# A change to a kernel

A Trainium2 kernel in raw Bass. Each change is traced through the code before it is run; then its result is given, and at the end why.

## The inputs

From the reference program:

~~~python
D_MODEL = 1024
BATCH = 1
SEQ = 512
DEPTH = 2
N_MEM = 256
EPS = 1e-6
MLA_HEADS = 8
MLA_Q_RANK = 384
MLA_KV_RANK = 256
MLA_NOPE = 64
MLA_ROPE = 32
MLA_V = 64
ROPE_BASE = 10000.0
Q_BLOCK = 128
HG_HEADS = 4
HG_KEY = 128
HG_VAL = 128
HG_CHUNK = 64
HG_KW = HG_HEADS * HG_KEY
HG_VW = HG_HEADS * HG_VAL
GM_GROUPS = 4
GM_GROUP_CH = 128
GM_CHUNK = 128
GM_WIDTH = GM_GROUPS * GM_GROUP_CH
X_HEADS = 4
X_HEAD_DIM = D_MODEL // X_HEADS
D_FF = -(-8 * D_MODEL // (3 * 256)) * 256
IN_SIZES = (MLA_Q_RANK, MLA_KV_RANK, MLA_ROPE,
            HG_KW, HG_KW, HG_VW, HG_VW,
            2 * GM_WIDTH,
            3 * D_MODEL)
IN_WIDTH = sum(IN_SIZES)
kernel_name = "hybrid_mla_hgrn2_gmlp_block"
_drawn_inputs = setup_inputs
def setup_inputs(seed: int = 0) -> dict:
    key = jax.random.key(seed)
    ks = iter(jax.random.split(key, 40))
    f32 = jnp.float32
    def w(shape, fan_in):
        return jax.random.normal(next(ks), shape, f32) * fan_in ** -0.5
    def gain(shape):
        return 1.0 + 0.05 * jax.random.normal(next(ks), shape, f32)
    L = DEPTH
    x = jax.random.normal(next(ks), (BATCH, SEQ, D_MODEL), f32)
    mem = jax.random.normal(next(ks), (BATCH, N_MEM, D_MODEL), f32)
    offset = jax.random.randint(next(ks), (BATCH, 1), 0, 1024, dtype=jnp.int32)
    positions = offset + jnp.arange(SEQ, dtype=jnp.int32)[None, :]
    return {
        "x": x, "mem": mem, "positions": positions,
        "mix_norm": gain((L, D_MODEL)),
        "w_in": w((L, D_MODEL, IN_WIDTH), D_MODEL),
        "mla_q_norm": gain((L, MLA_Q_RANK)),
        "mla_w_uq": w((L, MLA_Q_RANK, MLA_HEADS * (MLA_NOPE + MLA_ROPE)), MLA_Q_RANK),
        "mla_kv_norm": gain((L, MLA_KV_RANK)),
        "mla_w_ukv": w((L, MLA_KV_RANK, MLA_HEADS * (MLA_NOPE + MLA_V)), MLA_KV_RANK),
        "hg_lower_bounds": 0.5 * jax.random.normal(next(ks), (L, HG_KW), f32),
        "hg_head_norm": gain((L, HG_VAL)),
        "gm_ln_g": gain((L, GM_WIDTH)),
        "gm_ln_b": 0.02 * jax.random.normal(next(ks), (L, GM_WIDTH), f32),
        "gm_w_s": w((L, GM_GROUPS, GM_CHUNK, GM_CHUNK), GM_CHUNK),
        "gm_b_s": 1.0 + 0.02 * jax.random.normal(next(ks), (L, GM_GROUPS, GM_CHUNK), f32),
        "w_branch_a": w((L, MLA_HEADS * MLA_V, D_MODEL), MLA_HEADS * MLA_V),
        "w_branch_b": w((L, HG_VW, D_MODEL), HG_VW),
        "w_branch_c": w((L, GM_WIDTH, D_MODEL), GM_WIDTH),
        "w_mix_out": w((L, D_MODEL, D_MODEL), D_MODEL),
        "xa_norm": gain((L, D_MODEL)),
        "mem_norm": gain((L, D_MODEL)),
        "xa_w_q": w((L, D_MODEL, D_MODEL), D_MODEL),
        "xa_w_kv": w((L, D_MODEL, 2 * D_MODEL), D_MODEL),
        "xa_w_o": w((L, D_MODEL, D_MODEL), D_MODEL),
        "ffn_norm": gain((L, D_MODEL)),
        "ffn_w_in": w((L, D_MODEL, 2 * D_FF), D_MODEL),
        "ffn_w_out": w((L, D_FF, D_MODEL), D_FF),
        "final_norm": gain((D_MODEL,)),
    }
def setup_inputs(seed=0):
    import zlib
    import numpy as np
    out = dict(_drawn_inputs(seed))
    spreads = {}
    factors = {'mla_q_norm': 8.0,
     'mla_kv_norm': 6.441,
     'hg_lower_bounds': 12.187,
     'gm_ln_g': 3.35,
     'gm_ln_b': 8.0,
     'gm_b_s': 6.175,
     'xa_norm': 8.0,
     'mem_norm': 5.479}
    for name, (base, spread) in spreads.items():
        noise = np.random.default_rng([zlib.crc32(name.encode()), seed]).standard_normal(out[name].shape)
        drawn = base * np.exp(spread * noise) if base else spread * noise
        out[name] = __import__('jax').numpy.asarray(drawn.astype(out[name].dtype))
    for name, factor in factors.items():
        out[name] = (out[name] * factor).astype(out[name].dtype)
    return out
~~~

## The kernel

This version passes the check below. Parts that the changes do not touch are left out, as marked.

~~~python
from contextlib import ExitStack
import numpy as np
import concourse.bass as bass
from concourse import mybir
F32 = mybir.dt.float32
F32R = mybir.dt.float32r
BF16 = mybir.dt.bfloat16
I32 = mybir.dt.int32
ALU = mybir.AluOpType
ACT = mybir.ActivationFunctionType
AX = mybir.AxisListType
P = 128
DM, T, L, NM = 1024, 512, 2, 256
EPS = 1e-6
KT = DM // P
TT = T // P
QR, KVR, NOPE, ROPE, VD, HA = 384, 256, 64, 32, 64, 8
HG, CH = 4, 32
NCH = T // CH
XH, XD = 4, 256
FF = 2816
FT = FF // P
O_CQ, O_CKV = 0, QR
O_KR = O_CKV + KVR
O_HQ = O_KR + ROPE
O_HF, O_HI, O_HG = O_HQ + 512, O_HQ + 1024, O_HQ + 1536
O_GU = O_HQ + 2048
O_GV = O_GU + 512
O_GATE = O_GV + 512
NEG = -1e30
VECS = [("mix_norm", 8, L), ("final_norm", 8, 1), ("xa_norm", 8, L), ("mem_norm", 8, L), ("ffn_norm", 8, L), ("mla_q_norm", 3, L),
        ("mla_kv_norm", 2, L), ("hg_head_norm", 1, L), ("gm_ln_g", 4, L), ("gm_ln_b", 4, L),
        ("hg_lower_bounds", 4, L)]
VROW, VCUR, VN = {}, {}, {}
# ... lines 35 to 39 left out
VROWS, VCOLS = _r, _c
LEVELS = [16, 8, 4, 2, 1]
NL = len(LEVELS)
CUM, SUF = NL, NL + 1
C_ID, C_TRI, C_IDB, C_NEGB, C_SEG = 0, P, 2 * P, 5 * P // 2, 3 * P
C_MASK = C_SEG
C_FREQ = C_MASK + (NL + 1) * CH
CCOLS = C_FREQ + 2
TABLES = 4
# ... lines 49 to 54 left out
    for c0, v in ((C_IDB, np.eye(P)), (C_NEGB, np.where(i[None, :] > i[:, None], NEG, 0.0))):
# ... lines 56 to 65 left out
PART_OF = [(3,), (0, 1), (2,)]
PARTS = 3 * HA // 4
def part(s):
    return s // 3, PART_OF[s % 3]
def key_blocks(blocks):
    return [(kb, [i for i in blocks if i >= kb]) for kb in range(max(blocks) + 1)]
# ... lines 72 to 104 left out
PLAN = plan()
READERS_PLAN = list(PLAN)
# ... lines 107 to 109 left out
UNITS = [s[1:] for s in PLAN if s[0] == "u"]
UNIT_AT = {s: n for n, s in enumerate(UNITS)}
NU = len(UNITS)
FO_KT = [8, 8, 6]
GATES = [u for u in UNITS if u[0][:5] == "gate_"]
GATE_AT = {u: i for i, u in enumerate(GATES)}
Y_OF = [("y_" + u[0][-1], u[1]) for u in GATES]
NS, NR = 4, 3
LEFT_OUT = UNIT_AT[("y_b", 3)]
PLACE = [n + (n >= LEFT_OUT) for n in range(NU)]
assert (NU + 1) % NS == 0 and (NU + 1) % NR == 0
def user(place):
    return place - (place >= LEFT_OUT)
def freed(n):
    places = [PLACE[n] + NS] + ([PLACE[n] + 1 + NS] if PLACE[n] + 1 == LEFT_OUT else [])
    return [user(q) for q in places if q != LEFT_OUT and user(q) < NU]
TOKEN_MAJOR = ("gv", "hi")
PRODUCTS = {"qn": 2, "qr": 2, "kn": 4, "v": TT}
TRANSFERS = {"qn": QR // P, "qr": QR // P, "kn": KVR // P, "v": KVR // P}
def last_of(name, j):
    return ("u", name, j * PRODUCTS[name] + PRODUCTS[name] - 1) if name in PRODUCTS else ("u", name, j)
# ... lines 131 to 146 left out
def build(nc, a, out, known):
# ... lines 148 to 151 left out
    with ExitStack() as ctx:
        sems = {}
        def sem(name):
            if name not in sems:
                sems[name] = ctx.enter_context(nc.semaphore(name))
            return sems[name]
        for e in ("tensor", "vector", "scalar", "gpsimd"):
            sem(e + "_done")
        def did(engine, *step):
            count[engine] = count.get(engine, 0) + 1
            counted["mark"][step] = (engine, phase[0], count[engine])
            return sem(engine + "_done"), 1
        def after(l, *step):
            engine, of, n = mark.get(step, ("tensor", "before", 1))
            s = sem(engine + "_done")
            if of == "before":
                return s, n
            b, t = base.get(engine, 1), total.get(engine, 1)
            if of == "after":
                return s, b + L * t + n
            if phase[0] == "after":
                return s, b + (L - 1) * t + n
            return s, l * t + (b + n)
        def own(l, engine):
            n = count.get(engine, 0)
            s = sem(engine + "_done")
            if phase[0] == "before":
                return s, n
            b, t = base.get(engine, 1), total.get(engine, 1)
            return (s, l * t + (b + n)) if phase[0] == "layer" else (s, b + L * t + n)
        def before(l, *step):
            engine, _, n = mark.get(step, ("tensor", "before", 1))
            b, t = base.get(engine, 1), total.get(engine, 1)
            return sem(engine + "_done"), l * t + max(b + n - t, 1)
        def earlier(l, engine):
            b, t = base.get(engine, 1), total.get(engine, 1)
            return sem(engine + "_done"), l * t + b
        def starts(engine):
            phase[0] = "before"
            count[engine] = 0
        def layers(engine):
            counted["base"][engine] = count[engine]
            phase[0] = "layer"
            count[engine] = 0
        def ends(engine):
            counted["total"][engine] = count[engine]
            phase[0] = "after"
            count[engine] = 0
        TILE = 2048
        start = (nc.sbuf_base + 31) // 32 * 32
        def at(name, tile, shape, dt=F32):
            return nc.alloc_sbuf_tensor_at(name, shape, dt, offset=start + int(tile * TILE))
        xT = at("xT", 0, [P, KT, T])
# ... lines 205 to 213 left out
        ones = at("ones", 52, [P, P])
# ... lines 215 to 230 left out
        RA, RB, RC = B0 + 8, B0 + 16, B0 + 24
        gate = at("gate", RC, [P, 2, T])
        ytmp = at("ytmp", RC + 2, [P, T])
        sqs = at("sqs", RC + 3, [P, T])
        sq = at("sq", RC + 4, [P, 2, T])
# ... lines 236 to 239 left out
        W = RC + 8
# ... lines 241 to 312 left out
        otok = at("otok", W, [P, TT, DM])
        PS = ctx.enter_context(nc.psum_tensor("PS", [P, 8, 512], F32))
        def bank(*step):
            return PS[:, bank_of.get(step, 0), :]
        def heads_of(t, s):
            quad, blocks = part(s)
            return t[:, 2 * quad:2 * quad + 2, blocks[0] * P:(blocks[-1] + 1) * P]
        def col(name, j=0):
            return cur[:, VCUR[name] + j:VCUR[name] + j + 1]
        block = ctx.enter_context(nc.Block())
        def low_done(l, n):
            return sem("weights_low"), l * NU + (n + 1 + NR)
        def source(l, name, j):
            def cols(w, lo, n, k0=0, kt=None):
                rows_ = w.shape[1] if kt is None else kt * P
                return w[bass.ds(l, 1), k0:k0 + rows_, lo:lo + n].rearrange("o (k p) n -> p (o k) n", p=P)
            win = a["w_in"]
            at_in = {"gu": O_GU, "hq": O_HQ, "hf": O_HF, "hg": O_HG, "cq": O_CQ, "ckv": O_CKV,
                     "gate_a": O_GATE, "gate_b": O_GATE + DM, "gate_c": O_GATE + 2 * DM}
            if name in TOKEN_MAJOR:
                return cols(win, O_GV if name == "gv" else O_HI, HG * P, j * 2 * P, 2)
            if name in at_in:
                return cols(win, at_in[name] + j * P, P)
            if name == "kr":
                return cols(win, O_KR, ROPE)
            if name in ("y_a", "y_b", "y_c"):
                return cols(a["w_branch_" + name[-1]], j * P, P)
            if name == "mix":
                return cols(a["w_mix_out"], j * P, P)
            if name == "xk":
                return cols(a["xa_w_kv"], j * P, P)
            if name == "xv":
                return cols(a["xa_w_kv"], DM + (j // 4) * 512, 512, (j % 4) * 2 * P, 2)
            if name == "xq":
                return cols(a["xa_w_q"], j * P, P)
            if name == "xo":
                return cols(a["xa_w_o"], j * P, P)
            if name == "fg":
                return cols(a["ffn_w_in"], j * P, P)
            if name == "fu":
                return cols(a["ffn_w_in"], FF + j * P, P)
            return cols(a["ffn_w_out"], (j // 3) * P, P, sum(FO_KT[:j % 3]) * P, FO_KT[j % 3])
        def quarter(n):
            c = slice(n * DM // 4, (n + 1) * DM // 4)
            return xin[:, :, c], a["x"][0].rearrange("(i p) d -> p i d", p=P)[:, :, c]
        def transfers(n):
            return TRANSFERS.get(UNITS[n][0], 1)
        def weights_of(n, t, slots, b=0):
            kt, m = shape_of(*UNITS[n])
            t = t[:, PLACE[n] % slots, :]
            if UNITS[n][0] in ("qn", "kn"):
                t = t[:, 0:kt * m]
                return t.rearrange("p (f e b c) -> p b f e c" if slots == NR else "p (f b e c) -> p b f e c", e=2, b=2, c=NOPE)[:, b]
            if UNITS[n][0] != "kr":
                return t[:, 0:kt * m]
            if slots == NR:
                return t[:, 0:KT * ROPE].rearrange("p (k o c) -> p k o c", o=1, c=ROPE).broadcast_to([P, KT, 4, ROPE])
            return t[:, 0:kt * m].rearrange("p (k g c) -> p k g c", g=4, c=ROPE)
        @block.sync
        def _(sp):
            starts("sync")
            sp.dma_start(*quarter(0)).then_inc(sem("x_in0"), 16)
            sp.dma_start(rows[0:VROWS, :], a["vectors"]).then_inc(sem("vectors_in"), 16)
            sp.dma_start(*quarter(1)).then_inc(sem("x_in1"), 16)
            sp.sem_inc(sem("weights_low"), NR)
            layers("sync")
            with sp.Fori(0, L) as l:
                for n, (name, j) in enumerate(UNITS):
                    kt, m = shape_of(name, j)
                    sp.wait_ge(*low_done(l, user(PLACE[n] - NR)))
                    if (name, j) == ("cq", 0) or name in ("qn", "qr", "kn", "v"):
                        sp.sem_inc(sem("cq_slot_free"), 1)
                    into = sem(f"raw_in{PLACE[n] % NR}")
                    if name == "kr":
                        m = ROPE
                    dst = raw[:, PLACE[n] % NR, 0:kt * m].rearrange("p (k n) -> p k n", k=kt)
                    if name in ("v", "kn"):
                        c0 = NOPE if name == "v" else 0
                        src = a["mla_w_ukv"][bass.ds(l, 1)].rearrange("o (k p) (h c) -> p (o k) h c", p=P, c=NOPE + VD)
                        dst = dst.rearrange("p k (h c) -> p k h c", c=VD)
                        for k in range(kt):
                            sp.dma_start(dst[:, k], src[:, k, :, c0:c0 + VD]).then_inc(into, 16)
                    elif name == "qn":
                        src = a["mla_w_uq"][bass.ds(l, 1)].rearrange("o (k p) (h c) -> p (o k) h c", p=P, c=NOPE + ROPE)
                        dst = dst.rearrange("p k (h c) -> p k h c", c=NOPE)
                        for k in range(kt):
                            sp.dma_start(dst[:, k], src[:, k, 4 * j:4 * j + 4, 0:NOPE]).then_inc(into, 16)
                    elif name == "qr":
                        src = a["mla_w_uq"][bass.ds(l, 1)].rearrange("o (k p) (h c) -> p (o k) h c", p=P, c=NOPE + ROPE)
                        dst = dst.rearrange("p k (h c) -> p k h c", c=ROPE)
                        for k in range(kt):
                            sp.dma_start(dst[:, k], src[:, k, :, NOPE:NOPE + ROPE]).then_inc(into, 16)
                    else:
                        sp.dma_start(dst, source(l, name, j)).then_inc(into, 16)
            ends("sync")
        def raw_in(l, n):
            s = PLACE[n] % NR
            same = [q for q in range(NU) if PLACE[q] % NR == s]
            return sem(f"raw_in{s}"), l * 16 * sum(map(transfers, same)) + 16 * sum(transfers(q) for q in same if q <= n)
        @block.gpsimd
        def _(pool):
            starts("gpsimd")
            nc.gpsimd.memset(ones[:], 1.0).then_inc(*did("gpsimd", "ones"))
            for kt in range(KT - 1):
                pool.wait_ge(*after(None, "x0", kt))
                if kt:
                    pool.wait_ge(*own(None, "gpsimd"))
                nc.gpsimd.tensor_tensor(sqs[:] if kt == 0 else sq[:, 0, :], xT[:, kt, :], xT[:, kt, :], ALU.mult).then_inc(*did("gpsimd", "sq", "start", kt))
                if kt:
                    pool.wait_ge(*own(None, "gpsimd"))
                    nc.gpsimd.tensor_tensor(sqs[:], sqs[:], sq[:, 0, :], ALU.add).then_inc(*did("gpsimd", "sqs", "start", kt))
            layers("gpsimd")
            ends("gpsimd")
        @block.tensor
        def _(pe):
            starts("tensor")
            readers, fresh = [None] * 8, [False] * 8
            turn = [0]
            def take(l, step, reader, keep=False):
                b = 7 if keep else turn[0] % 7
                turn[0] += not keep
                if fresh[b]:
                    pe.wait_ge(*before(l, *last_reader.get(b, ("x0", 0))))
                elif readers[b]:
                    pe.wait_ge(*after(l, *readers[b]))
                fresh[b] = False
                readers[b] = reader
                counted["bank"][step] = b
                return PS[:, b, :]
            pe.wait_ge(sem("ident_in"), 16)
            for kt in range(KT):
                b = take(None, ("x_t", kt), ("x0", kt))
                if kt % 2 == 0:
                    pe.wait_ge(sem(f"x_in{kt // 2}"), 16)
                for i in range(TT):
                    last = nc.tensor.transpose(b[:, i * P:(i + 1) * P], xin[:, i, kt * P:(kt + 1) * P], ident[:])
                last.then_inc(*did("tensor", "x_t", kt))
                if kt == 0:
                    b = take(None, ("vecs_t",), ("vecs",))
                    pe.wait_ge(sem("vectors_in"), 16)
                    nc.tensor.transpose(b[:, 0:VROWS], rows[0:VROWS, :], ident[0:VROWS, 0:VROWS]).then_inc(*did("tensor", "vecs_t"))
            pe.wait_ge(*after(None, "x0", KT - 2))
            pe.wait_ge(*after(None, "x0", KT - 1))
            layers("tensor")
            BEGUN = {"xo": KT // 2, "y_a": 2}
            def unit(l, name, j, begin=False):
                n = UNIT_AT[(name, j)]
                s = PLACE[n] % NS
# ... lines 461 to 464 left out
                else:
                    pe.wait_ge(*low_done(l, n))
                def product(o, xh, xl, first=True, last=True, key=None, k0=0, ks=None):
                    for k in ks or range(kts):
                        if key:
                            pe.wait_ge(*after(l, *key(k)))
                        w0, w1 = wH[:, s, k * m:(k + 1) * m], wL[:, s, k * m:(k + 1) * m]
                        nc.tensor.matmul(o, w0, xh(k0 + k), start=(first and k == 0), stop=False)
                        nc.tensor.matmul(o, w0, xl(k0 + k), start=False, stop=False)
                        ins = nc.tensor.matmul(o, w1, xh(k0 + k), start=False, stop=(last and k == kts - 1))
                    return ins
                def in_two(xh, xl, key):
                    if begin:
                        return product(take(l, me, ("ev", name, j)), xh, xl, key=key, ks=range(BEGUN[name]))
                    return product(PS[:, counted["bank"][me], :], xh, xl, key=key, ks=range(BEGUN[name], kts))
# ... lines 480 to 494 left out
                        pe.wait_ge(sem("mix_h_ready"), l * KT + kts * (j + 1))
# ... lines 496 to 542 left out
                    ins = product(take(l, me, ("ev", name, j)), tile(mgH), tile(mgL), key=key)
                elif name == "xk":
                    key = (lambda k: ("m_lo", k)) if j == 0 else None
                    ins = product(take(l, me, ("ev", name, j))[:, 0:NM], tile(mH), tile(mL), key=key)
# ... lines 547 to 559 left out
                    ins = in_two(tile(xoH), tile(xoL), key) if j < 2 else product(take(l, me, ("ev", name, j)), tile(xoH), tile(xoL), key=key)
# ... lines 561 to 797 left out
                            ins.then_inc(*did("tensor", "x_v", h, d))
                counted["last"] = dict(enumerate(readers))
                counted["pad"] = known.get("pad", -turn[0] % 7)
            ends("tensor")
            fresh[:] = [False] * 8
            readers[:] = [last_reader.get(b) for b in range(8)]
            for i, g in [(0, 0), (1, 0), (2, 0), (3, 0), (0, 1), (1, 1), (2, 1), (3, 1)]:
                if (i, g) == (TT - 1, 1):
                    o = take(None, ("nrm", "final"), ("std", "final"), keep=True)
                    pe.wait_ge(*after(None, "sqs", "final"))
                    for q in range(TT):
                        ins = nc.tensor.matmul(o[:, q:q + 1], sqs[:, q * P:(q + 1) * P], ones[:, 0:1], start=True, stop=True)
                    ins.then_inc(*did("tensor", "nrm", "final"))
                o = take(None, ("out_t", i, g), ("otok", i, g))
                pe.wait_ge(*after(None, "final_g", 4 * g + 3))
                for k in range(4):
                    ins = nc.tensor.transpose(o[:, k * P:(k + 1) * P], xT[:, 4 * g + k, i * P:(i + 1) * P], ident[:])
                ins.then_inc(*did("tensor", "out_t", i, g))
        @block.scalar
        def _(act):
# ... lines 818 to 820 left out
            act.dma_start(*quarter(3)).then_inc(sem("x_in3"), 16)
            for t, c0 in ((tri[:], C_TRI), (freq, C_FREQ), (identB[:].bitcast(F32), C_IDB), (negB[:].bitcast(F32), C_NEGB)):
                act.dma_start(t, a["consts"][:, c0:c0 + t.shape[-1]]).then_inc(sem("tables_in"), 16)
            def high(l, which, j, gain_):
                nc.scalar.activation(hH[:, j, :], xT[:, j, :], ACT.Copy, scale=gain_).then_inc(*did("scalar", "h_hi", which, j))
            def square_of(l, which, j):
                nc.scalar.activation(sqs[:] if j == 0 else sq[:, j % 2, :], xT[:, j, :], ACT.Square)\
                    .then_inc(*did("scalar", "sq", which, j))
            def x_in(kt):
                act.wait_ge(*after(None, "x_t", kt))
                nc.scalar.activation(xT[:, kt, :], bank("x_t", kt), ACT.Copy).then_inc(*did("scalar", "x0", kt))
            def high_in(kt):
                act.wait_ge(*after(None, "x0", kt))
                if kt == 0:
                    act.wait_ge(*after(None, "vecs"))
                high(None, "start", kt, vecs[:, VROW["mix_norm"] + kt:VROW["mix_norm"] + kt + 1])
            x_in(0)
            high_in(0)
            high_in(1)
            for kt in (2, 4, 6):
                x_in(kt)
            high_in(2)
            high_in(3)
            layers("scalar")
            def split(l, n):
                act.wait_ge(*raw_in(l, n))
                if PLACE[n] >= NS:
                    nm, j = UNITS[user(PLACE[n] - NS)]
                    act.wait_ge(*after(l, *last_of(nm, j)))
                else:
                    act.wait_ge(*before(l, "u", *UNITS[user(PLACE[n] - NS + NU + 1)]))
                if UNITS[n][0] in ("qn", "kn"):
                    nc.scalar.activation(weights_of(n, wH, NS, 1), weights_of(n, raw, NR, 1), ACT.Copy)
                nc.scalar.activation(weights_of(n, wH, NS), weights_of(n, raw, NR), ACT.Copy).then_inc(*did("scalar", "hi", n))
            def residual(l, j, which, last_unit):
                act.wait_ge(*after(l, "ev", last_unit, j))
                if which != "mix" or j < KT // 2:
                    high(l, which, j, col({"mix": "mix_norm", "xa": "xa_norm", "ffn": "ffn_norm"}[which], j))
                if j >= 3:
                    act.wait_ge(*after(l, "sqs", which, j - 2))
                square_of(l, which, j)
            def root(l, which):
                act.wait_ge(*after(l, "nrm", which))
                nc.scalar.activation(rh[:], bank("nrm", which), ACT.Sqrt, scale=1.0 / DM, bias=EPS).then_inc(*did("scalar", "std", which))
            with act.Fori(0, L) as l:
                split(l, 0)
                split(l, 1)
                act.wait_ge(*earlier(l, "vector"))
                act.wait_ge(*after(None, "x0", KT - 2))
                act.wait_ge(*after(None, "x0", KT - 1))
                for k in (4, 5):
                    high(l, "mix_last", k, col("mix_norm", k))
                split(l, 2)
                for k in (6, 7):
                    high(l, "mix_last", k, col("mix_norm", k))
                square_of(l, "mix_last", KT - 1)
# ... lines 877 to 883 left out
                for step in READERS_PLAN:
# ... lines 885 to 1091 left out
                    elif kind == "mem":
                        for k in range(KT):
                            act.wait_ge(*after(l, "m_t", k // 2))
                            nc.scalar.activation(mH[:, k, :], bank("m_t", k // 2)[:, (k % 2) * NM:(k % 2 + 1) * NM], ACT.Copy,
                                                 scale=col("mem_norm", k)).then_inc(*did("scalar", "m_hi", k))
                    elif kind == "x_s":
                        h = step[1]
# ... lines 1099 to 1120 left out
                        nc.scalar.activation(mgH[:, j, :], acc[:, j, :], ACT.Copy, scale=0.5).then_inc(*did("scalar", "mg_hi", j))
                    if kind == "u" and step[1] == "fu":
                        j = step[2]
                        act.wait_ge(*after(l, "ev", "fu", j))
                        nc.scalar.activation(fH[:, j, :], fm[:, j % 2, :], ACT.Copy).then_inc(*did("scalar", "f_hi", j))
            ends("scalar")
            for kt in range(KT):
                act.wait_ge(*after(None, "ev", "fo", kt) if kt >= KT // 2 else (sem("mix_h_ready"), L * KT + kt + 1))
                if kt == KT - 1:
                    nc.scalar.activation(sq[:, kt % 2, :], xT[:, kt, :], ACT.Square).then_inc(*did("scalar", "sq", "final"))
                nc.scalar.activation(xT[:, kt, :], xT[:, kt, :], ACT.Copy, scale=vecs[:, VROW["final_norm"] + kt:VROW["final_norm"] + kt + 1])\
                    .then_inc(*did("scalar", "final_g", kt))
            act.wait_ge(*after(None, "nrm", "final"))
            nc.scalar.activation(rft, bank("nrm", "final")[:, 0:TT], ACT.Sqrt, scale=1.0 / DM, bias=EPS)\
                .then_inc(*did("scalar", "std", "final"))
            act.wait_ge(*after(None, "rstd", "final"))
            for i in range(TT):
                act.wait_ge(*after(None, "out_t", i, 0))
                nc.scalar.activation(otok[:, i, 0:512], bank("out_t", i, 0), ACT.Copy, scale=rft[:, i:i + 1]).then_inc(*did("scalar", "otok", i, 0))
            for i in range(TT):
                act.wait_ge(*after(None, "otok", i, 0))
                act.wait_ge(*after(None, "otok", i, 1))
                act.dma_start(out[0, i * P:(i + 1) * P, :], otok[:, i, :]).then_inc(sem("out_stored"), 16)
            act.wait_ge(sem("out_stored"), 16 * TT)
        @block.vector
        def _(dve):
            starts("vector")
            V = nc.vector
            dve.wait_ge(*after(None, "vecs_t"))
            V.tensor_copy(vecs[:, 0:VROWS], bank("vecs_t")[:, 0:VROWS]).then_inc(*did("vector", "vecs"))
            dve.wait_ge(*after(None, "vecs"))
            V.tensor_copy(cur[:, VCUR["mix_norm"]:VCUR["mix_norm"] + KT], vecs[:, VROW["mix_norm"]:VROW["mix_norm"] + KT])\
                .then_inc(*did("vector", "cur", "start"))
            def low_x(l, which, j, hi, gain_):
                dve.wait_ge(*after(l, "h_hi", hi, j))
                V.scalar_tensor_tensor(out=hL[:, j, :], in0=xT[:, j, :], scalar=gain_, in1=hH[:, j, :].bitcast(F32),
                                       op0=ALU.mult, op1=ALU.subtract)\
                    .then_inc(*((sem("mix_h_ready"), 1) if which == "mix" else did("vector", "h_lo", which, j)))
            def add_square(l, which, j, sq_of, last=False):
                if j < 1:
                    return
                dve.wait_ge(*after(l, "sq", sq_of, j))
                dve.wait_ge(*own(l, "vector"))
                V.tensor_tensor(sqs[:], sqs[:], sq[:, j % 2, :], ALU.add).then_inc(
                    *(did("vector", "sqs", which) if last else did("vector", "sqs", which, j)))
            def x_in(kt):
                dve.wait_ge(*after(None, "x_t", kt))
                V.tensor_copy(xT[:, kt, :], bank("x_t", kt)).then_inc(*did("vector", "x0", kt))
            def low_in(kt):
                low_x(None, "mix", kt, "start", vecs[:, VROW["mix_norm"] + kt:VROW["mix_norm"] + kt + 1])
            x_in(1)
            low_in(0)
            low_in(1)
            for kt in (3, 5, 7):
                x_in(kt)
            low_in(2)
            low_in(3)
            layers("vector")
            def residual(l, name, j, which, step):
                dve.wait_ge(*after(l, *step))
                V.tensor_tensor(xT[:, j, :], xT[:, j, :], bank(*step) if name != "fo" else bank("fo", j), ALU.add)\
                    .then_inc(*did("vector", "ev", name, j))
                g = {"mix": "mix_norm", "xa": "xa_norm", "ffn": "ffn_norm"}[which]
                for k in ([j - 1] if j and name != "fo" else []) + ([KT - 1] if j == KT - 1 and which != "mix" else []):
                    low_x(l, which, k, which, col(g, k))
                    add_square(l, which, k, which, last=(k == KT - 1))
            def normed(l, me, dst, src, scale):
                V.tensor_tensor(dst, src, scale, ALU.mult).then_inc(*did("vector", *me))
            def low(l, dst, src, hi, waits, *step):
                dve.wait_ge(*after(l, *waits))
                V.tensor_tensor(dst, src, hi.bitcast(F32), ALU.subtract).then_inc(*did("vector", *step))
# ... lines 1192 to 1211 left out
            def weight_low(l, n):
                dve.wait_ge(*after(l, "hi", n))
                if UNITS[n][0] in ("qn", "kn"):
                    V.tensor_tensor(weights_of(n, wL, NS, 1), weights_of(n, raw, NR, 1), weights_of(n, wH, NS, 1).bitcast(F32), ALU.subtract)
                V.tensor_tensor(weights_of(n, wL, NS), weights_of(n, raw, NR), weights_of(n, wH, NS).bitcast(F32), ALU.subtract)\
                    .then_inc(sem("weights_low"), 1)
            with dve.Fori(0, L) as l:
                dve.wait_ge(*earlier(l, "vector"))
                weight_low(l, 0)
                weight_low(l, 1)
                for k in (4, 5):
                    low_x(l, "mix", k, "mix_last", col("mix_norm", k))
                weight_low(l, 2)
                for k in (6, 7):
                    low_x(l, "mix", k, "mix_last", col("mix_norm", k))
                weight_low(l, 3)
# ... lines 1228 to 1231 left out
                for step in READERS_PLAN:
                    kind = step[0]
                    if step == ("norm", "mix"):
                        dve.wait_ge(*after(l, "std", "mix"))
                        V.reciprocal(rmt[:], rmt[:]).then_inc(*did("vector", "rstd", "mix"))
                    elif kind == "norm":
                        which = step[1]
                        dve.wait_ge(*after(l, "std", which))
                        V.reciprocal(rh[:], rh[:]).then_inc(*did("vector", "rstd", which))
                    elif kind == "lb":
                        R = VROW["hg_lower_bounds"]
# ... lines 1243 to 1254 left out
                        dve.wait_ge(*after(l, "lb_exp"))
                        V.tensor_tensor(top, lay(lbw[:, 1], 0), lay(lbw[:, 1], 1), ALU.add).then_inc(*did("vector", "lb_sum"))
                        for k in range(2, L):
                            dve.wait_ge(*own(l, "vector"))
# ... lines 1259 to 1507 left out
                            V.tensor_copy(cur[:, VCUR["mix_norm"]:VCUR["mix_norm"] + KT], vecs[:, bass.ds(l * KT + (VROW["mix_norm"] + KT), KT)])\
# ... lines 1509 to 1541 left out
                    elif kind == "u":
# ... lines 1543 to 1591 left out
                        elif name[:2] == "y_":
# ... lines 1593 to 1596 left out
                            dst = acc[:, j, :] if name == "y_c" else ytmp[:]
                            V.scalar_tensor_tensor(out=dst, in0=gate[:, i % 2, :], scalar=1.0, in1=b, op0=ALU.add, op1=ALU.mult).then_inc(*did("vector", "ev", name, j))
                            if name != "y_c":
                                dve.wait_ge(*own(l, "vector"))
                                V.tensor_tensor(acc[:, j, :], acc[:, j, :], ytmp[:], ALU.add).then_inc(*did("vector", "acc", name, j))
                            if name == "y_a":
                                for k in ([j - 1] if j else []) + ([7] if j == 7 else []):
# ... lines 1604 to 1606 left out
                        elif name in ("cq", "ckv"):
# ... lines 1608 to 1611 left out
                            if j:
                                s_, t, m_ = (sqs[:], sq[:, j % 2, :], 2) if name == "cq" else (ytmp[:], csq[:], 1)
                                dve.wait_ge(*after(l, "ev", name, j))
                                dve.wait_ge(*own(l, "vector"))
                                V.tensor_tensor(s_, s_, t, ALU.add).then_inc(
                                    *(did("vector", "norm_" + name[1:] + "_sum") if j == m_ else did("vector", "nq", j)))
                            if name == "ckv":
# ... lines 1619 to 1621 left out
                        elif name == "mix":
                            residual(l, name, j, "xa", step)
                        elif name == "xo":
                            residual(l, name, j, "ffn", step)
                        elif name == "fo" and j % 3 == 1 and j > 3:
                            k = j // 3 - 1
                            if k < KT // 2:
                                low_x(l, "mix", k, "mix", col("mix_norm", k))
                            add_square(l, "mix", k, "mix")
                        elif name == "fo" and j % 3 == 2:
                            residual(l, name, j // 3, "mix", step)
                        elif name == "fu":
                            dve.wait_ge(*after(l, *step))
# ... lines 1635 to 1639 left out
                            for k in ([j - 1] if j else []) + ([FT - 1] if j == FT - 1 else []):
                                low(l, fL[:, k, :], fm[:, k % 2, :], fH[:, k, :], ("f_hi", k), "f_lo", k)
                    if kind == "u":
                        for q in freed(UNIT_AT[step[1:]]):
                            weight_low(l, q)
            ends("vector")
            dve.wait_ge(*after(None, "sq", "final"))
            dve.wait_ge(*own(None, "vector"))
            V.tensor_tensor(sqs[:], sqs[:], sq[:, (KT - 1) % 2, :], ALU.add).then_inc(*did("vector", "sqs", "final"))
            dve.wait_ge(*after(None, "std", "final"))
            V.reciprocal(rft, rft).then_inc(*did("vector", "rstd", "final"))
            dve.wait_ge(*own(None, "vector"))
            for i in range(TT):
                dve.wait_ge(*after(None, "out_t", i, 1))
                V.tensor_scalar(otok[:, i, 512:DM], bank("out_t", i, 1), rft[:, i:i + 1], None, ALU.mult).then_inc(*did("vector", "otok", i, 1))
    return counted
def kernel(**inputs):
# ... lines 1657 to 1662 left out
    for _ in range(3):
        nc = bacc.Bacc("TRN2", target_bir_lowering=False, num_devices=1, dynamic_dma_scratch_size=1024)
        a = {name: nc.dram_tensor("in_" + name, v.shape, mybir.dt.from_np(v.dtype), kind="ExternalInput").ap()
             for name, v in arrays.items()}
        out = nc.dram_tensor("out", (1, T, DM), F32, kind="ExternalOutput").ap()
# ... lines 1668 to 1671 left out
~~~

## The check

Each version is built for the chip and then run in the instruction-level simulator with its race detector on. The run must end, and the outputs must be finite and agree with the reference within bounds. A version can fail by a data race, a semaphore race, a deadlock, NaN or inf, wrong values, a read of memory that it has not written, or a refusal by the build. The simulator fills memory that was never written with NaN and refuses most reads of bytes that still belong to an earlier tile.

## Change 1, to the kernel above

~~~diff
--- before.py
+++ after.py
@@ -355,6 +355,8 @@
         def quarter(n):
             c = slice(n * DM // 4, (n + 1) * DM // 4)
             return xin[:, :, c], a["x"][0].rearrange("(i p) d -> p i d", p=P)[:, :, c]
+        def stored(i, c0, c1):
+            return out[0, i * P:(i + 1) * P, c0:c1], otok[:, i, c0:c1]
         def transfers(n):
             return TRANSFERS.get(UNITS[n][0], 1)
         def weights_of(n, t, slots, b=0):
@@ -374,7 +376,8 @@
             sp.dma_start(*quarter(0)).then_inc(sem("x_in0"), 16)
             sp.dma_start(rows[0:VROWS, :], a["vectors"]).then_inc(sem("vectors_in"), 16)
             sp.dma_start(*quarter(1)).then_inc(sem("x_in1"), 16)
-            sp.sem_inc(sem("weights_low"), NR)
+            sp.wait_ge(sem("x_in0"), 16)
+            sp.sem_inc(sem("weights_low"), 1)
             layers("sync")
             with sp.Fori(0, L) as l:
                 for n, (name, j) in enumerate(UNITS):
@@ -405,6 +408,12 @@
                     else:
                         sp.dma_start(dst, source(l, name, j)).then_inc(into, 16)
             ends("sync")
+            for i in range(TT - 1):
+                sp.wait_ge(*after(None, "otok", i, 0))
+                sp.wait_ge(*after(None, "otok", i, 1))
+                sp.dma_start(*stored(i, 0, DM)).then_inc(sem("out_stored"), 16)
+            sp.wait_ge(*after(None, "otok", TT - 1, 1))
+            sp.dma_start(*stored(TT - 1, 512, DM)).then_inc(sem("out_stored"), 16)
         def raw_in(l, n):
             s = PLACE[n] % NR
             same = [q for q in range(NU) if PLACE[q] % NR == s]
@@ -412,15 +421,18 @@
         @block.gpsimd
         def _(pool):
             starts("gpsimd")
-            nc.gpsimd.memset(ones[:], 1.0).then_inc(*did("gpsimd", "ones"))
-            for kt in range(KT - 1):
-                pool.wait_ge(*after(None, "x0", kt))
-                if kt:
+            nc.gpsimd.memset(ones[:], 1.0).then_inc(*did("gpsimd", "ones_set"))
+            pool.wait_ge(sem("x_in3"), 16)
+            pool.sem_inc(sem("weights_low"), NR - 1)
+            pool.wait_ge(sem("weights_low"), NR + 2)
+            pool.wait_ge(*after(None, "sq", "start", 0))
+            pool.wait_ge(*after(None, "x0", KT - 1))
+            for kt in range(1, KT - 1):
+                if kt > 1:
                     pool.wait_ge(*own(None, "gpsimd"))
-                nc.gpsimd.tensor_tensor(sqs[:] if kt == 0 else sq[:, 0, :], xT[:, kt, :], xT[:, kt, :], ALU.mult).then_inc(*did("gpsimd", "sq", "start", kt))
-                if kt:
-                    pool.wait_ge(*own(None, "gpsimd"))
-                    nc.gpsimd.tensor_tensor(sqs[:], sqs[:], sq[:, 0, :], ALU.add).then_inc(*did("gpsimd", "sqs", "start", kt))
+                nc.gpsimd.tensor_tensor(sq[:, 0, :], xT[:, kt, :], xT[:, kt, :], ALU.mult).then_inc(*did("gpsimd", "sq", "start", kt))
+                pool.wait_ge(*own(None, "gpsimd"))
+                nc.gpsimd.tensor_tensor(sqs[:], sqs[:], sq[:, 0, :], ALU.add).then_inc(*did("gpsimd", "sqs", "start", kt))
             layers("gpsimd")
             ends("gpsimd")
         @block.tensor
@@ -439,8 +451,15 @@
                 readers[b] = reader
                 counted["bank"][step] = b
                 return PS[:, b, :]
+            def busy(n):
+                for _ in range(n):
+                    nc.tensor.matmul(PS[:, 7, 0:P], ones[:], ones[:], start=True, stop=True)
+            pe.wait_ge(*after(None, "ones_set"))
+            busy(9)
             pe.wait_ge(sem("ident_in"), 16)
             for kt in range(KT):
+                if kt == 2:
+                    busy(8)
                 b = take(None, ("x_t", kt), ("x0", kt))
                 if kt % 2 == 0:
                     pe.wait_ge(sem(f"x_in{kt // 2}"), 16)
@@ -451,7 +470,8 @@
                     b = take(None, ("vecs_t",), ("vecs",))
                     pe.wait_ge(sem("vectors_in"), 16)
                     nc.tensor.transpose(b[:, 0:VROWS], rows[0:VROWS, :], ident[0:VROWS, 0:VROWS]).then_inc(*did("tensor", "vecs_t"))
-            pe.wait_ge(*after(None, "x0", KT - 2))
+            busy(6)
+            pe.wait_ge(*after(None, "x0", KT - 4))
             pe.wait_ge(*after(None, "x0", KT - 1))
             layers("tensor")
             BEGUN = {"xo": KT // 2, "y_a": 2}
@@ -801,12 +821,15 @@
             ends("tensor")
             fresh[:] = [False] * 8
             readers[:] = [last_reader.get(b) for b in range(8)]
+            norm_bank = take(None, ("nrm", "final"), ("std", "final"), keep=True)
+            pe.wait_ge(*after(None, "sqs", "mix", KT - 2))
+            for q in range(TT):
+                nc.tensor.matmul(norm_bank[:, q:q + 1], sqs[:, q * P:(q + 1) * P], ones[:, 0:1], start=(q == 0), stop=False, skip_group_check=True)
             for i, g in [(0, 0), (1, 0), (2, 0), (3, 0), (0, 1), (1, 1), (2, 1), (3, 1)]:
-                if (i, g) == (TT - 1, 1):
-                    o = take(None, ("nrm", "final"), ("std", "final"), keep=True)
-                    pe.wait_ge(*after(None, "sqs", "final"))
+                if (i, g) == (0, 1):
+                    pe.wait_ge(*after(None, "sq", "final"))
                     for q in range(TT):
-                        ins = nc.tensor.matmul(o[:, q:q + 1], sqs[:, q * P:(q + 1) * P], ones[:, 0:1], start=True, stop=True)
+                        ins = nc.tensor.matmul(norm_bank[:, q:q + 1], sq[:, (KT - 1) % 2, q * P:(q + 1) * P], ones[:, 0:1], start=False, stop=True, skip_group_check=True)
                     ins.then_inc(*did("tensor", "nrm", "final"))
                 o = take(None, ("out_t", i, g), ("otok", i, g))
                 pe.wait_ge(*after(None, "final_g", 4 * g + 3))
@@ -837,10 +860,10 @@
             x_in(0)
             high_in(0)
             high_in(1)
-            for kt in (2, 4, 6):
+            square_of(None, "start", 0)
+            for kt in (2, 4):
                 x_in(kt)
-            high_in(2)
-            high_in(3)
+            nc.scalar.preload_act_table_set("silu_and_others")
             layers("scalar")
             def split(l, n):
                 act.wait_ge(*raw_in(l, n))
@@ -854,7 +877,7 @@
                 nc.scalar.activation(weights_of(n, wH, NS), weights_of(n, raw, NR), ACT.Copy).then_inc(*did("scalar", "hi", n))
             def residual(l, j, which, last_unit):
                 act.wait_ge(*after(l, "ev", last_unit, j))
-                if which != "mix" or j < KT // 2:
+                if which != "mix" or j < 2:
                     high(l, which, j, col({"mix": "mix_norm", "xa": "xa_norm", "ffn": "ffn_norm"}[which], j))
                 if j >= 3:
                     act.wait_ge(*after(l, "sqs", which, j - 2))
@@ -864,10 +887,13 @@
                 nc.scalar.activation(rh[:], bank("nrm", which), ACT.Sqrt, scale=1.0 / DM, bias=EPS).then_inc(*did("scalar", "std", which))
             with act.Fori(0, L) as l:
                 split(l, 0)
+                act.wait_ge(*before(l, "ev", "fo", 3))
+                act.wait_ge(*after(None, "x0", KT - 4))
+                act.wait_ge(*after(None, "x0", KT - 1))
+                for k in (2, 3):
+                    high(l, "mix_last", k, col("mix_norm", k))
                 split(l, 1)
                 act.wait_ge(*earlier(l, "vector"))
-                act.wait_ge(*after(None, "x0", KT - 2))
-                act.wait_ge(*after(None, "x0", KT - 1))
                 for k in (4, 5):
                     high(l, "mix_last", k, col("mix_norm", k))
                 split(l, 2)
@@ -1124,8 +1150,9 @@
                         act.wait_ge(*after(l, "ev", "fu", j))
                         nc.scalar.activation(fH[:, j, :], fm[:, j % 2, :], ACT.Copy).then_inc(*did("scalar", "f_hi", j))
             ends("scalar")
+            nc.scalar.preload_act_table_set("sqrt_and_others")
             for kt in range(KT):
-                act.wait_ge(*after(None, "ev", "fo", kt) if kt >= KT // 2 else (sem("mix_h_ready"), L * KT + kt + 1))
+                act.wait_ge(*after(None, "ev", "fo", kt) if kt >= 2 else (sem("mix_h_ready"), L * KT + kt + 1))
                 if kt == KT - 1:
                     nc.scalar.activation(sq[:, kt % 2, :], xT[:, kt, :], ACT.Square).then_inc(*did("scalar", "sq", "final"))
                 nc.scalar.activation(xT[:, kt, :], xT[:, kt, :], ACT.Copy, scale=vecs[:, VROW["final_norm"] + kt:VROW["final_norm"] + kt + 1])\
@@ -1137,11 +1164,9 @@
             for i in range(TT):
                 act.wait_ge(*after(None, "out_t", i, 0))
                 nc.scalar.activation(otok[:, i, 0:512], bank("out_t", i, 0), ACT.Copy, scale=rft[:, i:i + 1]).then_inc(*did("scalar", "otok", i, 0))
-            for i in range(TT):
-                act.wait_ge(*after(None, "otok", i, 0))
-                act.wait_ge(*after(None, "otok", i, 1))
-                act.dma_start(out[0, i * P:(i + 1) * P, :], otok[:, i, :]).then_inc(sem("out_stored"), 16)
-            act.wait_ge(sem("out_stored"), 16 * TT)
+            act.wait_ge(*own(None, "scalar"))
+            act.dma_start(*stored(TT - 1, 0, 512)).then_inc(sem("out_stored"), 16)
+            act.wait_ge(sem("out_stored"), 16 * (TT + 1))
         @block.vector
         def _(dve):
             starts("vector")
@@ -1171,10 +1196,8 @@
             x_in(1)
             low_in(0)
             low_in(1)
-            for kt in (3, 5, 7):
+            for kt in (3, 5, 6, 7):
                 x_in(kt)
-            low_in(2)
-            low_in(3)
             layers("vector")
             def residual(l, name, j, which, step):
                 dve.wait_ge(*after(l, *step))
@@ -1218,6 +1241,8 @@
             with dve.Fori(0, L) as l:
                 dve.wait_ge(*earlier(l, "vector"))
                 weight_low(l, 0)
+                for k in (2, 3):
+                    low_x(l, "mix", k, "mix_last", col("mix_norm", k))
                 weight_low(l, 1)
                 for k in (4, 5):
                     low_x(l, "mix", k, "mix_last", col("mix_norm", k))
@@ -1625,7 +1650,7 @@
                             residual(l, name, j, "ffn", step)
                         elif name == "fo" and j % 3 == 1 and j > 3:
                             k = j // 3 - 1
-                            if k < KT // 2:
+                            if k < 2:
                                 low_x(l, "mix", k, "mix", col("mix_norm", k))
                             add_square(l, "mix", k, "mix")
                         elif name == "fo" and j % 3 == 2:
@@ -1643,9 +1668,6 @@
                         for q in freed(UNIT_AT[step[1:]]):
                             weight_low(l, q)
             ends("vector")
-            dve.wait_ge(*after(None, "sq", "final"))
-            dve.wait_ge(*own(None, "vector"))
-            V.tensor_tensor(sqs[:], sqs[:], sq[:, (KT - 1) % 2, :], ALU.add).then_inc(*did("vector", "sqs", "final"))
             dve.wait_ge(*after(None, "std", "final"))
             V.reciprocal(rft, rft).then_inc(*did("vector", "rstd", "final"))
             dve.wait_ge(*own(None, "vector"))
~~~

### Trace

1. The hunks, in order.
 - `stored(i, c0, c1)` is a new slice helper over `out` and `otok`.
 - sync start: `weights_low` gets 1 instead of NR = 3, after a wait on `x_in0`.
 - sync end: four output DMAs, on `out_stored`.
 - gpsimd: mark `ones` becomes `ones_set`. Pool adds NR-1 = 2 to `weights_low` after `x_in3`, then waits for 5. Square 0 leaves Pool, and squares 1..6 use `sq[:, 0]` and `sqs`.
 - tensor start: `busy` matmuls into bank 7, and the `x0` wait changes from 6 to 4.
 - tensor end: the final norm is two accumulated passes in bank 7.
 - scalar start: square 0, x_in 2 and 4, a table preload.
 - scalar and vector layers: high and low parts of chunks 2, 3 move to the layer head. The `KT // 2` tests become 2.
 - scalar end: preload, waits, one half-row store.
 - vector start and end: x_in 6 is added, low_in 2 and 3 and the final `sqs` add are removed.

2. `stored` and the output DMAs. SP stores rows 0..2 after `otok` (i,0) and (i,1), then columns 512..1023 of row 3 after (3,1). ACT stores columns 0..511 of row 3 after `own(None, "scalar")`, whose count includes (3,0). That is 3+1+1 = 5 DMAs, and the wait is 16 * (TT + 1) = 80. The total needs every increment, so mixing two queues on this semaphore is harmless. The byte ranges are disjoint and cover the output.

3. `weights_low`, the thresholds. `low_done(l, n)` waits for `l * NU + n + 1 + NR`. For SP in layer 0, n=0 gives `user(-3)`, threshold 1. n=1 gives 2, n=2 gives 3, n=3 gives 4. SP's own increment makes the first wait pass. PE's wait for unit 0 is 4, for unit 1 it is 5.

4. Who can make the value 2? Pool executes `pool.sem_inc(sem("weights_low"), NR - 1)` after `x_in3`. DVE executes `weight_low(0, 0)`, `.then_inc(sem("weights_low"), 1)`. The second depends on `hi` 0, which depends on `raw_in` of unit 0, and SP issued that DMA before it reached its wait for 2. So DVE's increment does not depend on SP passing that wait. In the passing code SP had added all 3 itself, so waits 1, 2, 3 were met by its own increment and every DVE increment came later in a chain.

5. Is DVE's first increment ordered after Pool's by some other path? DVE reaches its layer after `x_in(7)`, which waits for `x_t` 7. PE's `x_t` 6 waited for `x_in3`. Both sides therefore follow the DMA's completion, but they are siblings of it. PE's only printed Pool wait at the start is `after(None, "ones_set")`, before Pool's `sem_inc`. ACT's `split(0)` waits on `raw_in` and a tensor count, and later on `earlier(l, "vector")`. No printed wait makes DVE, ACT or PE follow Pool's +2 before unit 0's low part. Lines 818 to 820, 461 to 464 and 1228 to 1231 are left out; the last lies after `weight_low(0)` anyway.

6. Consequence. SP's wait for 2 can be met by 1 + 2 from Pool or by 1 + 1 from DVE. If Pool is slow, DVE's unit 0 raises the value to 2, unit 1 is fetched, and unit 1's low part raises it to 3. Does this corrupt data? With Pool's 2 absent, a value of n+4 implies even more finished DVE units, so PE reads are safe. The raw slot of unit 1 is also free then. The count is benign in value terms, yet the wait is met by different, unordered increments, which is the semaphore race the check names. In the likely timing Pool's increment arrives first, since the x tile still has transposes to pass.

7. Pool's reads. It waits for `weights_low` 5, `sq start 0` and `x0` 7. `x0` 7 is now DVE's last, so chunks 1, 3, 5, 6 are covered by the cumulative count. Chunks 2 and 4 are written by ACT after square 0. Value 5 = 1+2+2 includes DVE unit 0 after `hi` 0, whose ACT count exceeds the preamble, so 2 and 4 are complete. The loop is kt 1..6: multiply into `sq[:, 0]`, own wait, add, own wait. No cycle appears: units 0 and 1 need nothing from Pool beyond the memset of `ones` and the +2, which precede its wait.

8. `busy`. `ones` is fp32 [P,P], memset and awaited through `ones_set`. The target is bank 7, columns 0..127, each matmul with start=True. `take` uses banks 0..6 unless `keep`, so transposes do not meet it. Nothing reads bank 7 before the layer, and the Trainium skill's TensorE page says matmuls complete in program order. PE's waits on `x0` 4 (ACT's last) and `x0` 7 (DVE's last) cover all chunks.

9. Chunks 2 and 3. `mix_h_ready`: start gives 2, each layer gives 6 at its head and 2 in `fo` (k = 0, 1). The total is 2 + 2*8 = 18 = `L * KT + 2`, and the final waits are 17 and 18. For kt >= 2 ACT waits `ev fo kt`; DVE no longer reads `xT` 2, 3 late, and its square additions read `sq`. At layer 0, `high` of 2 and 3 reads `cur`; the `x0` 7 wait counts past `cur start`. At layer 1, `before(l, "ev", "fo", 3)` covers the residual, and by then `cur` has served k=0. DVE's `weight_low(0)` needs `hi` 0, issued before ACT's new waits, so there is no cycle.

10. Final norm. PE waits `sqs mix 6`, a mark made at `fo` j=22, so `sqs` holds squares 0..6. Columns q=0..3: q=0 has start=True and clears the bank's bits; q=1..3 find clear bits and overwrite, as the Trainium skill's PSUM page describes. The second pass waits `sq final` and adds `sq[:, 1]` with start=False. Only banks 0..6 are written in between. ACT's write of `sq[:, 1]` follows `ev fo 7`, after DVE's k=5 add at j=19. The eight `out_t` takes cycle seven banks; the last waits on an `otok` from ACT after `nrm final`, already issued.

11. Preloads and the renamed mark. Copy and Square are cheap functions in every set, per the Trainium skill's ScalarE page. PE already followed the memset. Whether a left-out `after(..., "ones")` exists is not printed.

12. Weighing. Data accesses close everywhere in the printed lines, and the final norm, the riskiest new arithmetic, closes by the bits and `sq final`. What stays open is `weights_low`: Pool's +2 and DVE's first +1 have no order, and SP's wait for 2 accepts either. The values stay safe, so only a detector of semaphore ordering would object. The forecast is a semaphore race, with a pass as the close alternative.

Verdict before the run: it fails with a semaphore race (chance of passing: 42 in 100).

### Result

The version failed with a semaphore race.

~~~text
SemaphoreRace: DVE (I-11827) increments semaphore 107:weights_low from 3 to 4 and is not ordered after SP (I-15993)'s wait for it >= 2, which can be met by Pool (I-1641) (incremented it to 3) and also by this update: on hardware the wait may pass after either.
~~~

## Trying a fix

Steps 4 to 6 found it: the message's wait for 2 is SP's for unit 1, Pool's update to 3 is the added +2, and DVE's from 3 to 4 is unit 0's low part. SP must again own all NR counts, with the `x_in3` delay moved into its loop.

~~~diff
--- before.py
+++ after.py
@@ -378,5 +378,5 @@
             sp.dma_start(*quarter(1)).then_inc(sem("x_in1"), 16)
             sp.wait_ge(sem("x_in0"), 16)
-            sp.sem_inc(sem("weights_low"), 1)
+            sp.sem_inc(sem("weights_low"), NR)
             layers("sync")
             with sp.Fori(0, L) as l:
@@ -384,4 +384,6 @@
                     kt, m = shape_of(name, j)
                     sp.wait_ge(*low_done(l, user(PLACE[n] - NR)))
+                    if n == 1:
+                        sp.wait_ge(sem("x_in3"), 16)
                     if (name, j) == ("cq", 0) or name in ("qn", "qr", "kn", "v"):
                         sp.sem_inc(sem("cq_slot_free"), 1)
@@ -423,6 +425,4 @@
             starts("gpsimd")
             nc.gpsimd.memset(ones[:], 1.0).then_inc(*did("gpsimd", "ones_set"))
-            pool.wait_ge(sem("x_in3"), 16)
-            pool.sem_inc(sem("weights_low"), NR - 1)
             pool.wait_ge(sem("weights_low"), NR + 2)
             pool.wait_ge(*after(None, "sq", "start", 0))
~~~

SP's own 3 precedes its waits for 1, 2 and 3, and every DVE increment follows it through unit 0's transfer. Pool's wait for 5 counts SP's 3 and DVE's first two, and later DVE increments follow those. Unit 1 still waits for `x_in3`, which stays at 16, so layer 1 passes it. No cycle appears, because the x transfer needs no weights. The remaining risk is a second fault hidden in the changed start or final norm. Chance of passing: 82 in 100.

The patched version passed the check.

The pass confirms that SP's own `NR` counts, with Pool's +2 gone, remove the reported race; the patched version was not run on a chip. It cures the fault and keeps the delay: units 1 and later still follow `x_in3`. What goes is Pool's part in releasing them. Waiting on `x_in3` before the loop would also serve, but would hold unit 0 back too. The need of that added wait is not proven.

## Why change 1 failed

The rule comes from the message and the check: an increment that a wait did not count, and that could meet the wait in place of one it counted, must be ordered after the wait, or after the increments that the wait counted. DVE's first `weight_low` was ordered after neither SP's wait for 2 nor Pool's update. Before the change, SP's single update of `NR` met that wait, and DVE's came after it through unit 0's DMA.

By the code's arithmetic a chip would likely not be harmed: either increment leaves raw slot 1 free in layer 0, and PE's wait for 4 can be met only once DVE has finished unit 0, because the other increments total 3. Not run.

The trace in hindsight. The forecast was right. Steps 4 and 5 decided it, and what they say of DVE's first increment holds.

Step 11 goes too far where it credits Square to the ScalarE page: as fillers of every set that page names relu, copy, identity and abs, and not Square.

Step 11 left open a left-out use of mark `ones`; the patched version keeps `ones_set`, so the check found no fault from the rename. Its pass likewise leaves no failure from the final norm, the `busy` matmuls or the moved chunks in the simulator. Step 5 noted the left-out lines 818 to 820.

To carry over. When more than one engine increments a counting semaphore, as where its starting credits are divided, list for each wait every increment that could bring the count there, and require that any of these not counted by the wait is ordered after it, or after the increments that it counted.
